# A change to a kernel

A Trainium2 kernel in Tile. Each change is traced through the code before it is run; then its result is given, and at the end why.

## The inputs

From the reference program:

~~~python
D_MODEL = 1024
BATCH = 1
SEQ = 512
DEPTH = 2
HEAD_DIM = 64
ROT_DIM = HEAD_DIM // 4
ROPE_THETA = 500000.0
NORM_EPS = 1e-6
NEG_INF = -1e30
Q_BLOCK = 128
NSA_HEADS = 8
NSA_GROUPS = 2
NSA_HPG = NSA_HEADS // NSA_GROUPS
CMP_LEN = 32
CMP_STRIDE = 16
CMP_HIDDEN = 256
SLC_LEN = 64
SLC_TOPN = 8
WINDOW = 256
SB_HEADS = 8
GLA_HEADS = 4
GLA_DK = 64
GLA_DV = 128
GLA_RANK = 16
GLA_TAU = 16.0
GLA_CHUNK = 64
FOX_HEADS = 8
BRANCH_WIDTH = 512
N_BRANCH = 4
D_FF = 4 * D_MODEL
NSA_QW = NSA_HEADS * HEAD_DIM
NSA_KVW = NSA_GROUPS * HEAD_DIM
SB_W = SB_HEADS * HEAD_DIM
FOX_W = FOX_HEADS * HEAD_DIM
SPLITS = (NSA_QW, NSA_KVW, NSA_KVW, NSA_KVW, NSA_KVW, NSA_KVW, NSA_KVW, NSA_HEADS * 3,
          SB_W, SB_W, SB_W,
          GLA_HEADS * GLA_DK, GLA_HEADS * GLA_DK, GLA_HEADS * GLA_DV, GLA_RANK, GLA_HEADS * GLA_DV,
          FOX_W, FOX_W, FOX_W, FOX_HEADS,
          N_BRANCH * D_MODEL)
D_IN = sum(SPLITS)
kernel_name = 'hybrid_nsa_sb_gla_fox_block'
def setup_inputs(seed: int = 0) -> dict:
    key = jax.random.key(seed)
    ks = jax.random.split(key, 21)
    L = DEPTH
    def nrm(k, shape, scale):
        return jax.random.normal(k, shape, jnp.float32) * scale
    x = nrm(ks[0], (BATCH, SEQ, D_MODEL), 1.0)
    offset = jax.random.randint(ks[1], (BATCH, 1), 0, 4096, dtype=jnp.int32)
    positions = jnp.arange(SEQ, dtype=jnp.int32)[None, :] + offset
    return {
        'x': x,
        'positions': positions,
        'norm_mix': 1.0 + nrm(ks[2], (L, D_MODEL), 0.02),
        'w_in': nrm(ks[3], (L, D_MODEL, D_IN), D_MODEL ** -0.5),
        'b_gate': nrm(ks[4], (L, N_BRANCH * D_MODEL), 0.02),
        'nsa_cmp_pos_k': nrm(ks[5], (L, CMP_LEN, HEAD_DIM), 0.1),
        'nsa_cmp_pos_v': nrm(ks[6], (L, CMP_LEN, HEAD_DIM), 0.1),
        'nsa_cmp_wk1': nrm(ks[7], (L, CMP_LEN * HEAD_DIM, CMP_HIDDEN), (CMP_LEN * HEAD_DIM) ** -0.5),
        'nsa_cmp_wk2': nrm(ks[8], (L, CMP_HIDDEN, HEAD_DIM), CMP_HIDDEN ** -0.5),
        'nsa_cmp_wv1': nrm(ks[9], (L, CMP_LEN * HEAD_DIM, CMP_HIDDEN), (CMP_LEN * HEAD_DIM) ** -0.5),
        'nsa_cmp_wv2': nrm(ks[10], (L, CMP_HIDDEN, HEAD_DIM), CMP_HIDDEN ** -0.5),
        'gla_w_alpha': nrm(ks[11], (L, GLA_RANK, GLA_HEADS * GLA_DK), GLA_RANK ** -0.5),
        'gla_b_alpha': nrm(ks[12], (L, GLA_HEADS * GLA_DK), 0.1),
        'gla_norm': 1.0 + nrm(ks[13], (L, GLA_DV), 0.02),
        'fox_b_f': 2.0 + nrm(ks[14], (L, FOX_HEADS), 0.1),
        'w_branch': nrm(ks[15], (L, N_BRANCH, BRANCH_WIDTH, D_MODEL), BRANCH_WIDTH ** -0.5),
        'w_out': nrm(ks[16], (L, D_MODEL, D_MODEL), D_MODEL ** -0.5),
        'norm_ff': 1.0 + nrm(ks[17], (L, D_MODEL), 0.02),
        'w_ff1': nrm(ks[18], (L, D_MODEL, D_FF), D_MODEL ** -0.5),
        'w_ff2': nrm(ks[19], (L, D_FF, D_MODEL), D_FF ** -0.5),
        'norm_final': 1.0 + nrm(ks[20], (D_MODEL,), 0.02),
    }
def setup_inputs(seed=0):
    import zlib
    import numpy as np
    out = dict(_drawn_inputs(seed))
    spreads = {}
    factors = {'b_gate': 8.0,
     'nsa_cmp_pos_k': 38.438,
     'nsa_cmp_pos_v': 2.834,
     'gla_b_alpha': 3.258,
     'gla_norm': 6.758,
     'fox_b_f': 20.978,
     'norm_final': 8.802,
     'norm_ff': 3.177}
    for name, (base, spread) in spreads.items():
        noise = np.random.default_rng([zlib.crc32(name.encode()), seed]).standard_normal(out[name].shape)
        drawn = base * np.exp(spread * noise) if base else spread * noise
        out[name] = jnp.asarray(drawn.astype(out[name].dtype))
    for name, factor in factors.items():
        out[name] = (out[name] * factor).astype(out[name].dtype)
    return out
~~~

## The kernel

This version passes the check below. Parts that the changes do not touch are left out, as marked.

~~~python
import sys
import numpy as np
import concourse.bass as bass
import concourse.tile as tile
from concourse import mybir
F32 = mybir.dt.float32
F32R = mybir.dt.float32r
I32 = mybir.dt.int32
BF16 = mybir.dt.bfloat16
AF = mybir.ActivationFunctionType
OP = mybir.AluOpType
AX = mybir.AxisListType.X
PSUM = bass.MemoryType.PSUM
DRAM = bass.MemoryType.DRAM
P = 128
S = 512
D = 1024
KT = 8
EPS = 1e-6
NEG = -1.0e30
MAGIC = 12582912.0
TWO_PI_A = 6.28125
TWO_PI_B = 0.001934051513671875
TWO_PI_C = 1.2556659646e-06
HPI = 1.5707963267948966
PI = 3.1415925
LN_SET = "natural_log_exp_and_others"
C_GMIX, C_GFF, C_BG, C_BA, C_GN, C_BF, C_PEK, C_PEV = 0, 8, 16, 48, 50, 51, 52, 68
C_GF = 84
NSMALL = 92
K_ID, K_INV, K_NI, K_ONE = 0, 128, 129, 137
K_U, K_MC, K_MF, K_B2 = 0, 128, 256, 384
NCONST = 137 + 128
GLA_LEVELS = (64, 32, 16, 8, 4, 2)
def fb(ap):
    return ap.bitcast(F32)
class Dual:
    def __init__(self, f, r):
        self._f, self._r, self.live = f, r, True
    @property
    def f(self):
        assert self.live
        return self._f
    def __getitem__(self, i):
        assert self.live
        return self._r[i]
class Kern:
    def __init__(self, tc, A, out, depth, dbg=None):
        self.tc, self.nc, self.A, self.out, self.depth = tc, tc.nc, A, out, depth
        self.dbg = dbg or {}
        self.pools = []
        self.trace = None
        self.dma_low = False
        self.cidx = 0
    TAGS = dict(wh=(2, 1024), yh=(5, 512), gt=(2, 512), v2=(4, 512), v3=(4, 768), A=(5, 512), Q1=(3, 512),
                Q2=(2, 512), m=(2, 512), r=(3, 512), p=(4, 512), sh=(3, 512), sm=(5, 64), sx=(6, 16), ng=(4,
                32), bc=(6, 1), rb=(1, 512), rt=(1, 4), hid=(1, 256), qk=(3, 512), G=(2, 512))
    def t(self, tag, cols=512, dt=F32, parts=P):
        bufs, mx = self.TAGS[tag]
        assert cols <= mx
        self.n = getattr(self, "n", 0) + 1
        return self.sb.tile([parts, cols], dt, name=f"{tag}_{self.n}", tag=tag, bufs=bufs)
    DUAL = dict(wr=(3, 1024), yl=(6, 512), e=(6, 512))
    def duals(self):
        nc = self.nc
        total = sum(n * c * 4 for n, c in self.DUAL.values())
        base = (nc.sbuf_base + 31) // 32 * 32
        self.arena = nc.alloc_sbuf_tensor("arena", [P, total // 4], F32)
        self.ring = {}
        for tag, (n, c) in self.DUAL.items():
            bufs = []
            for i in range(n):
                f = nc.alloc_sbuf_tensor_at(f"{tag}{i}f", [P, c], F32, offset=base)
                r = nc.alloc_sbuf_tensor_at(f"{tag}{i}r", [P, c], F32R, offset=base)
                bufs.append([f, r, None])
                base += c * 4
            self.ring[tag] = [0, bufs]
    def tr(self, tag):
        return self.dual(tag) if tag in self.DUAL else self.t(tag, 512, F32R)
    def dual(self, tag):
        r = self.ring[tag]
        b = r[1][r[0] % len(r[1])]
        r[0] += 1
        if b[2] is not None:
            b[2].live = False
        b[2] = Dual(b[0], b[1])
        return b[2]
    def ps(self, tag, cols=512):
        self.n = getattr(self, "n", 0) + 1
        return self.pp.tile([P, cols], F32, name=f"p{tag}_{self.n}", tag="ps" + tag,
                            bufs=self.BANKS[tag])
    def const(self, name, shape, dt=F32):
        return self.cp.tile(shape, dt, name=name, bufs=1)
    def mm(self, o, l, r, start, stop=True):
        i = self.nc.tensor.matmul(o, l, r, start=start, stop=stop, skip_group_check=True)
        if self.trace is not None:
            f = sys._getframe(1)
            b = f.f_back
            self.trace[i.ins.name] = f"{f.f_code.co_name}:{f.f_lineno}<{b.f_code.co_name}:{b.f_lineno} c{self.cidx}"
    def debug(self, name, ap, part=None):
        if name in self.dbg:
            dst = self.dbg[name]
            self.nc.sync.dma_start(dst if part is None else dst[part], ap)
    BANKS = dict(d=2, s=6)
    HI = 2000
    def hi(self):
        return self.tc.high_priority(self.HI)
    def build(self):
        tc = self.tc
        self.duals()
        with tc.tile_pool(name="cp", bufs=1) as cp, tc.tile_pool(name="sb", bufs=1) as sb, \
                tc.tile_pool(name="pp", bufs=1, space=PSUM) as pp, \
                tc.tile_pool(name="dr", bufs=1, space=DRAM) as dr:
            self.cp, self.sb, self.pp, self.dr = cp, sb, pp, dr
            self.xs = dr.tile([P, KT, S], F32, name="xs")
            with self.tc.high_priority(5000):
                self.load_small(0)
            with self.tc.high_priority(3000):
                x = self.load_x(self.A["x"])
            self.setup()
            for l in range(self.depth):
                x = self.layer(l, x)
            self.final(x)
    def load_x(self, src):
        x = []
        for k in range(KT):
            xk = self.sb.tile([P, S], F32, name=f"x{k}", tag=f"mx{k}", bufs=1)
            self.nc.sync.dma_start(xk[:], src[:, k, :])
            x.append(xk)
        return x
    def load_small(self, l):
        self.small = self.sb.tile([P, NSMALL], F32, name="small", tag="small", bufs=1)
        self.nc.sync.dma_start(self.small[:], self.A["small"][l])
    def setup(self):
        nc, A = self.nc, self.A
# ... lines 136 to 146 left out
    def setup_more(self):
        nc, A, cst = self.nc, self.A, self.cst
# ... lines 149 to 151 left out
        nc.vector.tensor_copy(maskc[:], cs2[:, K_MC:K_MC + P])
        nc.vector.tensor_copy(maskf[:], cs2[:, K_MF:K_MF + P])
        self.maskc, self.maskf = maskc[:], maskf[:]
        U8 = mybir.dt.uint8
        mask2 = self.const("mask2", [P, P], U8)
        nc.vector.tensor_copy(mask2[:], cs2[:, K_B2:K_B2 + P])
        self.mask2 = mask2[:]
        ng = 64 + 256 * (len(GLA_LEVELS) - 1)
        self.gm = self.const("gm", [P, ng], U8)
        for c0 in (0, 704):
            st = self.t("v3", 704, I32)
            n = min(704, ng - c0)
            nc.sync.dma_start(st[:, 0:n], A["gm"][:, c0:c0 + n])
            nc.vector.tensor_copy(self.gm[:, c0:c0 + n], st[:, 0:n])
        self.cmpno = self.const("cmpno", [P, S], U8)
        self.rmask = self.const("rmask", [P, S], U8)
        for d, n in ((self.cmpno, "cmp"), (self.rmask, "rmask")):
            st = self.t("r", S, I32)
            nc.sync.dma_start(st[:], A[n])
            nc.vector.tensor_copy(d[:], st[:])
        self.B = []
        for i in range(4):
            b = self.const(f"B{i}", [P, S], F32R)
            nc.gpsimd.memset(fb(b[:]), 0.0)
            if i < 2:
                nc.gpsimd.memset(fb(b[64:96, :]), -1.0)
            else:
                nc.gpsimd.memset(fb(b[96:128, :]), -1.0)
            self.B.append(b)
        self.KC, self.VC = [], []
        for i in range(2):
            v = self.const(f"VC{i}", [P, P])
            k = self.const(f"KC{i}", [P, 192])
            nc.gpsimd.memset(v[:], 0.0)
            nc.gpsimd.memset(k[:], 0.0)
            self.VC.append(v)
            self.KC.append(k)
        posi = self.t("m", S, I32)
        nc.sync.dma_start(posi[:], A["pos"][0:1, :].to_broadcast([P, S]))
        ang = self.t("p")
        nc.vector.tensor_copy(ang[:], posi[:])
        nc.vector.tensor_scalar(ang[:], ang[:], cst[:, K_INV:K_INV + 1], None, OP.mult)
        n = self.t("p")
        nc.vector.tensor_scalar(n[:], ang[:], 1.0 / (2 * np.pi), MAGIC, OP.mult, OP.add)
        nc.vector.tensor_scalar(n[:], n[:], -MAGIC, None, OP.add)
        for c in (TWO_PI_A, TWO_PI_B, TWO_PI_C):
            nc.vector.scalar_tensor_tensor(ang[:], n[:], -c, ang[:], OP.mult, OP.add)
        nc.vector.tensor_scalar(ang[:], ang[:], -PI, PI, OP.max, OP.min)
        self.Sn = self.const("Sn", [P, S])
        self.Cn = self.const("Cn", [P, S])
        nc.scalar.activation(self.Sn[:], ang[:], AF.Sin)
        nc.scalar.activation(n[:], ang[:], AF.Abs)
        nc.vector.tensor_scalar(n[:], n[:], -1.0, HPI, OP.mult, OP.add)
        last = nc.scalar.activation(self.Cn[:], n[:], AF.Sin)
        self.Sc = self.const("Sc", [P, 32])
        self.Cc = self.const("Cc", [P, 32])
        for d, s in ((self.Sc, self.Sn), (self.Cc, self.Cn)):
            nc.vector.memset(d[:], 0.0)
            nc.vector.tensor_copy(d[:, 0:31], s[:, 31:S:16])
        self.back_to_exp(last)
    def back_to_exp(self, last):
        with self.tc.high_priority():
            ld = self.nc.scalar.preload_act_table_set(LN_SET)
        self.order(last, ld)
    def order(self, a, b):
        self.tc.add_manual_dep(b.ins, a.ins.name,
                               mybir.DependencyInfo(mybir.DependencyClass.NoSync, mybir.DependencyReason.DATA),
                               reason="table order")
    def sp(self, l, c, n=1, rows=slice(0, P)):
        return self.small[rows, c:c + n]
    def chunk(self, split=True, dma_low=False):
        nc = self.nc
        i = self.cidx
        self.cidx += 1
        with self.tc.high_priority(4000 if i == 0 else 2000):
            raw = self.dual("wr")
            nc.sync.dma_start(raw.f[:], self.A["w"][i])
            if not split:
                return raw.f[:]
            wh = self.t("wh", 1024, F32R)
            nc.scalar.activation(wh[:], raw.f[:], AF.Copy)
            if dma_low:
                nc.scalar.activation(raw[:], fb(wh[:]), AF.Copy, scale=-1.0)
                nc.gpsimd.dma_start(raw[:], self.A["w"][i].bitcast(F32R), accum_op=OP.add)
            else:
                nc.vector.tensor_sub(raw[:], raw.f[:], fb(wh[:]))
        return wh, raw
    def mtile(self, xh, xl):
        wh, wl = self.chunk(dma_low=self.dma_low)
        o = self.ps(self.dtag)
        n = len(xh)
        for k in range(n):
            s = slice(k * P, (k + 1) * P)
            self.mm(o[:], wh[:, s], xh[k][:], k == 0, False)
            self.mm(o[:], wl[:, s], xh[k][:], False, False)
            self.mm(o[:], wh[:, s], xl[k][:], False, k == n - 1)
        return o
    def mhalves(self, xh, xl):
        wh, wl = self.chunk(dma_low=self.dma_low)
        for h in range(2):
            t = slice(h * 256, h * 256 + 256)
            o = self.ps(self.dtag, 256)
            for k in range(KT):
                s = slice(k * P, (k + 1) * P)
                self.mm(o[:], wh[:, s], xh[k][:, t], k == 0, False)
                self.mm(o[:], wl[:, s], xh[k][:, t], False, False)
                self.mm(o[:], wh[:, s], xl[k][:, t], False, k == KT - 1)
            yield o, t
    def vproducts(self, bank):
        acc = [self.ps(bank) for _ in range(2)]
        for half in range(2):
            wh, wl = self.chunk()
            for k in range(4):
                for t in range(4):
                    o = acc[t // 2][:, (t % 2) * 256:(t % 2) * 256 + 256]
                    kk = half * 4 + k
                    s = slice(k * 256, (k + 1) * 256)
                    ts = slice(t * P, (t + 1) * P)
                    self.mm(o, self.hh[kk][:, ts], wh[:, s], kk == 0 and t % 2 == 0, False)
                    self.mm(o, self.hl[kk][:, ts], wh[:, s], False, False)
                    self.mm(o, self.hh[kk][:, ts], wl[:, s], False, kk == 7)
        return acc
    def vtiles(self, evac, acc=None):
        acc = acc or self.vproducts("d")
        with self.hi():
            for t in range(4):
                evac(t, acc[t // 2][:, (t % 2) * 256:(t % 2) * 256 + 256])
    def rms(self, x, bank, early, in_psum=False):
        nc = self.nc
        acc = self.t("m")
        add = nc.vector.tensor_add if early else nc.gpsimd.tensor_add
        for k in range(KT):
            if k == 0:
                nc.scalar.activation(acc[:], x[k][:], AF.Square)
            else:
                sq = self.t("p")
                nc.scalar.activation(sq[:], x[k][:], AF.Square)
                add(acc[:], acc[:], sq[:])
        ss = self.ps(bank)
        for t in range(4):
            self.mm(ss[:, t:t + 1], acc[:, t * P:(t + 1) * P], self.ones[:, 0:1], t == 0)
        r = self.t("rt", 4)
        nc.vector.tensor_scalar(r[:], ss[:, 0:4], 1.0 / D, EPS, OP.mult, OP.add)
        nc.gpsimd.tensor_tensor(r[:], r[:], self.mhalf[:], OP.pow)
        dg = self.t("m")
        nc.vector.tensor_tensor(dg[:].rearrange("p (a b) -> p a b", a=4),
                                self.ident.unsqueeze(1).to_broadcast([P, 4, P]),
                                r[:].unsqueeze(2).to_broadcast([P, 4, P]), OP.mult)
        pb = self.ps(bank)
        self.mm(pb[:], self.ones, dg[:], True)
        if in_psum:
            return pb, r
        rb = self.t("rb")
        nc.scalar.activation(rb[:], pb[:], AF.Copy)
        return rb, r
    def hsplit(self, k):
        hh = self.sb.tile([P, S], F32R, name=f"hh{k}", tag=f"hh{k}", bufs=1)
        hl = self.sb.tile([P, S], F32R, name=f"hl{k}", tag=f"hl{k}", bufs=1)
        return hh, hl
    def norm_split(self, x, gcol):
        nc = self.nc
        HH, HL = [], []
        for k in range(KT):
            hh, hl = self.hsplit(k)
            g = gcol[:, k:k + 1]
            nc.scalar.activation(hh[:], x[k][:], AF.Copy, scale=g)
            nc.vector.scalar_tensor_tensor(hl[:], x[k][:], g, fb(hh[:]), OP.mult, OP.subtract)
            HH.append(hh)
            HL.append(hl)
        return HH, HL
    def scaled(self, dst, o, scale=1.0):
        with self.hi():
            self.nc.vector.scalar_tensor_tensor(dst, o, scale, self.rb[0:o.shape[0], :], OP.mult, OP.mult)
    def final(self, x):
        nc = self.nc
        g = self.sp(self.l, C_GF, 8)
        acc = self.t("m")
        for k in range(KT - 1):
            sq = acc if k == 0 else self.t("p")
            nc.scalar.activation(sq[:], x[k][:], AF.Square)
            if k > 0:
                nc.vector.tensor_add(acc[:], acc[:], sq[:])
            nc.scalar.activation(x[k][:], x[k][:], AF.Copy, scale=g[:, k:k + 1])
        k = KT - 1
        for h in range(2):
            H = slice(h * 256, h * 256 + 256)
            with self.hi():
# ... lines 339 to 342 left out
                for t in range(2):
                    self.mm(ss[:, 256 + t:257 + t], sq[:, t * P:(t + 1) * P], self.ones[:, 0:1], t == 0)
                nc.scalar.activation(x[k][:, H], x[k][:, H], AF.Copy, scale=g[:, k:k + 1])
                r = self.t("rt", 2)
                nc.vector.tensor_scalar(r[:], ss[:, 256:258], 1.0 / D, EPS, OP.mult, OP.add)
                nc.gpsimd.tensor_tensor(r[:], r[:], self.mhalf[:, 0:2], OP.pow)
                dg = self.t("r", 256)
                nc.vector.tensor_tensor(dg[:].rearrange("p (a b) -> p a b", a=2),
                                        self.ident.unsqueeze(1).to_broadcast([P, 2, P]),
                                        r[:].unsqueeze(2).to_broadcast([P, 2, P]), OP.mult)
                rb = ss[:, 0:256]
                self.mm(rb, self.ones, dg[:], True)
            for k2 in range(4):
                o = self.t("p")
                for b in range(2):
                    nc.vector.tensor_mul(o[:, b * 256:b * 256 + 256], x[2 * k2 + b][:, H], rb)
                nc.sync.dma_start(self.out[:, 2 * k2:2 * k2 + 2, H], o[:].rearrange("p (a b) -> p a b", a=2))
    def layer(self, l, x):
        nc = self.nc
        self.l = l
        if l > 0:
            self.load_small(l)
        self.hh, self.hl = self.norm_split(x, self.sp(l, C_GMIX, 8))
        p0 = self.tc.cur_priority
        acc = [self.vproducts("s") for _ in range(2)]
        with self.tc.high_priority(self.tc.cur_priority - p0):
            self.rb, self.rt = self.rms(x, "d", l == 0)
        if l == 0:
            self.setup_more()
        else:
            for k in range(KT):
                nc.sync.dma_start(self.xs[:, k, :], x[k][:])
        for c in range(2):
            self.sb_v(c, acc[c])
        self.dtag = "d"
        self.mixed, self.begun = None, set()
        self.y, self.Ab, self.st, self.cd, self.gg, self.V = {}, [None] * 4, {}, {}, {}, {}
        gens = {}
        for it in MIXERS:
            f = getattr(self, it[0])
            if it[0] in STEPS:
                g = gens.get(it[:-1])
                if g is None:
                    g = gens[it[:-1]] = f(*it[1:-1])
                next(g, None)
            else:
                f(*it[1:])
        assert all(next(g, self) is self for g in gens.values())
        self.dtag = "s"
        rtags = ["yh"] * 5 + ["yl"] * 6 + ["e"] * 5
        rtags2 = ["v3"] * 4 + ["v2"] * 4 + ["A"] * 5 + ["sh"] * 3
        HH, HL = [], []
        for k in range(KT):
            hh, hl = self.tr(rtags2[k]), self.tr(rtags2[k + 8])
            nc.scalar.activation(hh[:], self.mixed[k][:], AF.Copy)
            nc.vector.tensor_sub(hl[:], self.mixed[k][:], fb(hh[:]))
            HH.append(hh)
            HL.append(hl)
        x = self.load_x(self.A["x"] if l == 0 else self.xs)
        for m in range(KT):
            o = self.mtile(HH, HL)
            nc.vector.tensor_add(x[m][:], x[m][:], o[:])
        self.hh, self.hl = self.norm_split(x, self.sp(l, C_GFF, 8))
        self.rb, self.rt = self.rms(x, "d", False)
        for g in range(4):
            tags = rtags if g % 2 == 0 else rtags2
            RH, RL = [], []
            for m in range(8):
                o = self.mtile(self.hh, self.hl)
                r = self.t("p")
                with self.hi():
                    nc.vector.scalar_tensor_tensor(r[:], o[:], 0.0, self.rb[:], OP.max, OP.mult)
                nc.scalar.activation(r[:], r[:], AF.Square)
                rh, rl = self.tr(tags[2 * m]), self.tr(tags[2 * m + 1])
                nc.scalar.activation(rh[:], r[:], AF.Copy)
                nc.vector.tensor_sub(rl[:], r[:], fb(rh[:]))
                RH.append(rh)
                RL.append(rl)
            self.dma_low = True
            for m in range(KT):
                last = l == self.depth - 1 and g == 3 and m == KT - 1
                for o, h in self.mhalves(RH, RL) if last else ((self.mtile(RH, RL), slice(0, S)),):
                    nc.vector.tensor_add(x[m][:, h], x[m][:, h], o[:])
            self.dma_low = False
        return x
    def ysplit(self, y):
        nc = self.nc
        yh = self.t("yh", 512, F32R)
        nc.scalar.activation(yh[:], y.f[:], AF.Copy)
        nc.vector.tensor_sub(y[:], y.f[:], fb(yh[:]))
        return yh, y
    def sigmoid(self, z):
        nc = self.nc
        nc.scalar.activation(z, z, AF.Exp, scale=-1.0)
        nc.scalar.activation(z, z, AF.Ln, bias=1.0)
        nc.scalar.activation(z, z, AF.Exp, scale=-1.0)
    def branch(self, n, qt):
        nc = self.nc
        yh, yl = [a for a, _ in self.y[n]], [b for _, b in self.y[n]]
        if qt == 0:
            for i in range(4):
                self.debug(f"y{n}", fb(yh[i][:]), i)
        if self.mixed is None:
            self.mixed = [self.sb.tile([P, S], F32, name=f"mixed{k}", tag=f"mx{k}", bufs=1) for k in range(KT)]
        gt = []
        for i in range(2):
            m = qt * 2 + i
            o = self.mtile(self.hh, self.hl)
            g = self.t("gt")
            self.scaled(g[:], o[:])
            nc.vector.tensor_scalar(g[:], g[:], self.sp(self.l, C_BG + n * 8 + m), -44.0, OP.add, OP.max)
            self.sigmoid(g[:])
            gt.append(g)
        wh, wl = self.chunk()
        new = qt not in self.begun
        self.begun.add(qt)
        for j in range(2):
            m = qt * 2 + j
            o = self.ps("d")
            for k in range(4):
                s = slice(k * 256 + j * P, k * 256 + j * P + P)
                self.mm(o[:], wh[:, s], yh[k][:], k == 0, False)
                self.mm(o[:], wl[:, s], yh[k][:], False, False)
                self.mm(o[:], wh[:, s], yl[k][:], False, k == 3)
            g = gt[j][:]
            with self.hi():
                nc.vector.tensor_mul(self.mixed[m][:] if new else g, o[:], g)
            if not new:
                nc.gpsimd.tensor_add(self.mixed[m][:], self.mixed[m][:], g)
    def qk_pair(self, b_tiles=None):
        nc = self.nc
        q32, k32 = self.t("qk"), self.t("qk")
        self.scaled(q32[:], self.mtile(self.hh, self.hl)[:], 0.125)
        self.scaled(k32[:], self.mtile(self.hh, self.hl)[:])
        out = []
        for b in range(2):
            rr, ro = slice(b * 64, b * 64 + 64), slice(64 - b * 64, 128 - b * 64)
            A, Q1, Q2 = (self.t(x, 512, F32R) for x in ("A", "Q1", "Q2"))
            self.kstack(k32[rr, :], A, None if b_tiles is None else b_tiles[b], b)
            nc.scalar.activation(Q1[rr, :], q32[rr, :], AF.Copy)
            nc.vector.tensor_copy(Q1[ro, :], q32[rr, :])
            d = rr if b_tiles is None else slice(0, 64)
            nc.vector.tensor_sub(Q2[d, :], q32[rr, :], fb(Q1[rr, :]))
            out.append((A, Q1, Q2))
        return out
    def kstack(self, k, A, B, b):
        nc = self.nc
        rr, ro = slice(b * 64, b * 64 + 64), slice(64 - b * 64, 128 - b * 64)
        nc.scalar.activation(A[rr, :], k, AF.Copy)
        nc.vector.tensor_sub(A[ro, :], k, fb(A[rr, :]))
        if B is not None:
            nc.vector.tensor_copy(B[0:64, :], k)
    def regions(self, S3, win):
        w0 = 384 if win else 512
        return [(S3[0][:, 0:w0], 0), (S3[1][:, 0:384], P), (S3[2][:, 0:256], 256), (S3[2][:, 256:512], 256)]
    def pass1(self, A, Q1, win=False):
        S3 = [self.ps("s") for _ in range(3)]
        for j, (o, q0) in enumerate(self.regions(S3, win)):
            self.mm(o, A[:, j * P:(j + 1) * P], Q1[:, q0:q0 + o.shape[1]], j < 3)
        return S3
    def pass2(self, S3, B, Q2, kr, win=False):
        for j, (o, q0) in enumerate(self.regions(S3, win)):
            self.mm(o, B[kr, j * P:(j + 1) * P], Q2[kr, q0:q0 + o.shape[1]], False)
    def rowmax(self, S3, dst, win, negc=None):
        nc = self.nc
        M = self.t("m")
        dg = [S3[0][:, 0:P], S3[1][:, 0:P], S3[2][:, 0:P], S3[2][:, 384:512]]
        for j in range(4):
# ... lines 511 to 513 left out
            else:
                nc.vector.scalar_tensor_tensor(ms, dg[j], negc[j], self.maskc, OP.add, OP.add)
        if win:
            F = self.t("r", 256)
# ... lines 518 to 523 left out
        for j, (o, q0) in enumerate(offs):
# ... lines 525 to 527 left out
            else:
                nc.vector.scalar_tensor_tensor(ms, o, negc[j], ms, OP.add, OP.max)
        R = self.t("sx", 16)
        nc.vector.tensor_reduce(R[:], M[:].rearrange("p (a b) -> p a b", b=32), axis=AX, op=OP.max, apply_transpose=True)
        R4 = self.t("sm", 64, parts=32)
        r4 = R4[:].rearrange("p (a b) -> p a b", b=4)
        for i in range(4):
            nc.gpsimd.tensor_copy(r4[:, :, i], R[32 * i:32 * i + 32, :])
        m = self.t("sx", 16, parts=32)
        nc.vector.tensor_reduce(m[:], r4, axis=AX, op=OP.max)
# ... lines 538 to 540 left out
    def probs(self, S3, win=False, bias=None, strict=False):
# ... lines 542 to 547 left out
        for j, (s, q0, tl) in enumerate(srcs):
# ... lines 549 to 551 left out
            nc.scalar.activation(d, s, AF.Exp, **kw)
            nc.gpsimd.affine_select(d[:, 0:P], d[:, 0:P], [[1, P]], OP.is_gt if strict else OP.is_ge, 0.0,
                                    base=0, channel_multiplier=-1)
            if win and j < 2:
                nc.gpsimd.affine_select(d[:, 256:384], d[:, 256:384], [[-1, P]], OP.is_gt, 0.0,
                                        base=0, channel_multiplier=1)
            out.append((d, q0))
        return out
    def pv(self, o, V, pr, start=True):
        for j, (p, q0) in enumerate(pr):
            self.mm(o[:, q0:q0 + p.shape[1]], V[j], p, j == 0 and start)
    def recip(self, s, rows):
        nc = self.nc
        r = self.t("r")
        nc.scalar.activation(r[rows, :], s, AF.Ln)
        nc.scalar.activation(r[rows, :], r[rows, :], AF.Exp, scale=-1.0)
        return r
    def v_plain(self, tag, c):
        if c == 0:
            self.V[tag] = [self.t(tag, 512) for _ in range(4)]
        V, nc = self.V[tag], self.nc
        self.vtiles(lambda t, o: nc.scalar.activation(V[t][:, c * 256:c * 256 + 256], o, AF.Copy,
                                                      scale=self.rt[:, t:t + 1]))
    def sb_v(self, c, acc):
        nc = self.nc
        if c == 0:
            self.vsb = {}
        def ev(t, o):
            v = self.sb.tile([P, S], F32R, name=f"vs{t}{c}", tag=f"mx{2 * t + c}", bufs=1)
            v4 = v[:].rearrange("p (h b) -> p h b", h=4)
            o4 = o.rearrange("p (h b) -> p h b", h=4)
            r = self.rt[:, t:t + 1]
            nc.scalar.activation(v4[:, :, 0:64], o4, AF.Copy, scale=r)
            nc.vector.scalar_tensor_tensor(v4[:, :, 64:128], o4, r, fb(v4[:, :, 0:64]), OP.mult, OP.subtract)
            self.vsb[t, c] = v
        self.vtiles(ev, acc)
    def sb_qk(self, i):
        self.st[1, i] = self.qk_pair()
    def sb_att(self, i):
        nc, st = self.nc, self.st[1, i]
        y = self.dual("yl")
        W = (512, 512, 256)
        for b in range(2):
# ... lines 595 to 598 left out
            E = [self.dual("e") for _ in range(3)]
# ... lines 600 to 606 left out
            F = [e.f for e in E]
            for n in range(3):
                e, s = F[n][:, 0:W[n]], S3[n][:, 0:W[n]]
                nc.scalar.activation(e, s, AF.Abs)
                nc.scalar.activation(e, e, AF.Exp, scale=-1.0)
                nc.scalar.activation(e, e, AF.Ln, bias=1.0)
                nc.vector.scalar_tensor_tensor(e, s, 0.0, e, OP.max, OP.add)
            yield
            def strict():
                for q in (3, 2, 0, 1):
                    d = at(F, q)[:, q * P:(q + 1) * P]
                    nc.gpsimd.affine_select(d, d, [[-1, P]], OP.is_gt, 0.0, base=0, channel_multiplier=1)
            strict()
            for q in (3, 2, 0, 1):
                c = at(F, q)[:, ::-1]
                nc.vector.tensor_tensor_scan(c, self.ones[:, 0:1].to_broadcast([P, (q + 1) * P]), c, 0.0, OP.mult, OP.add)
            for n in range(3):
                e = F[n][:, 0:W[n]]
# ... lines 625 to 634 left out
            H = []
            for n in range(3):
                hh = self.t("sh", 512, F32R)
                nc.scalar.activation(hh[:, 0:W[n]], S3[n][:, 0:W[n]], AF.Copy)
                nc.vector.tensor_sub(E[n][:, 0:W[n]], S3[n][:, 0:W[n]], fb(hh[:, 0:W[n]]))
                H.append(hh)
            yield
# ... lines 642 to 647 left out
            r = self.t("r")
            nc.scalar.activation(r[rr, :], o[64:128, :], AF.Copy)
            nc.vector.tensor_add(y.f[rr, :], o[0:64, :], r[rr, :])
            if b == 0:
                yield
        self.y.setdefault(1, []).append(self.ysplit(y))
    def vpair_evac(self, V, pair0):
        nc = self.nc
        def ev(t, o):
            v = V[t][:, pair0 * 192:(pair0 + 2) * 192].rearrange("p (a b) -> p a b", b=192)
            s = o.rearrange("p (a b) -> p a b", b=128)
            nc.scalar.activation(v[:, :, 0:64], s[:, :, 0:64], AF.Copy, scale=self.rt[:, t:t + 1])
            nc.scalar.activation(v[:, :, 128:192], s[:, :, 64:128], AF.Copy, scale=self.rt[:, t:t + 1])
            nc.gpsimd.memset(v[:, :, 64:128], 1.0)
        return ev
    def fox_v(self, c):
        if c == 0:
            self.vfox = [self.t("v3", 768) for _ in range(4)]
        self.vtiles(self.vpair_evac(self.vfox, 2 * c))
    def small_proj(self):
        nc = self.nc
        o = self.mtile(self.hh, self.hl)
        self.smallp = self.sb.tile([P, S], F32, name="smallp", tag="smallp", bufs=1)
        self.scaled(self.smallp[:], o[:])
        R = slice(64, 72)
        z = self.smallp[R, :]
        nc.vector.tensor_scalar(z, z, self.sp(self.l, C_BF, 1, R), None, OP.add)
        e = self.t("m")
        self.logsig(z, e[R, :])
        c = self.t("m")
        nc.vector.tensor_tensor_scan(c[R, :], self.ones[R, 0:1].to_broadcast([8, S]), e[R, :], 0.0, OP.mult, OP.add)
        pc = self.ps("s")
        for j in range(4):
# ... lines 681 to 686 left out
        self.gd = self.dr.tile([24, S], F32, name="gd", tag="gd", bufs=2)
        nc.sync.dma_start(self.gd[:], g)
    def fox_qk(self, i):
        self.st[3, i] = self.qk_pair(self.B)
    def fox(self, i):
# ... lines 692 to 709 left out
        self.y.setdefault(3, []).append(self.ysplit(y))
    def rope(self, o, scale, r=None):
        nc = self.nc
        x = self.t("qk")
        r = x if r is None else r
        self.scaled(x[:], o[:], scale)
        s = self.t("qk")
        nc.vector.stream_shuffle(s[:], x[:], list(range(8, 16)) + list(range(0, 8)) + list(range(16, 32)))
        nc.gpsimd.tensor_mul(s[:], s[:], self.Sn[:])
        nc.vector.tensor_mul(r[:], x[:], self.Cn[:])
        nc.vector.tensor_add(r[:], r[:], s[:])
        return r
    def compress_in(self, pecol):
# ... lines 723 to 726 left out
        for hf in range(2):
# ... lines 728 to 733 left out
            for g in range(2):
                nc.gpsimd.tensor_copy(d[:, :, g * 32 + 31], self.sp(self.l, pecol + hf * 8, 8))
            out.append(d)
        return out
    def cmp_in(self, i):
        if i == 0:
            self.load_wsm(0)
            self.hid = self.t("hid", 256)
        self.cd[i] = self.compress_in((C_PEK, C_PEV)[i])
    def cmp_step(self, i, c):
        nc, d = self.nc, self.cd[i]
        w = self.chunk(False).rearrange("p (l m) -> p l m", l=4)
        o = self.ps("d", 128)
        hv = o[:].rearrange("p (t c) -> p t c", t=2)
# ... lines 748 to 757 left out
        if c == 3:
            for t in range(2):
                ht = self.hid[:, i * 128 + t * 64:i * 128 + t * 64 + 64]
                bc = self.t("bc", 1)
                nc.vector.tensor_copy(bc[:], ht[:, 31:32])
                nc.vector.tensor_scalar(ht, ht, bc[:], None, OP.add)
    def load_wsm(self, i):
        self.wsm = self.sb.tile([P, 256], F32, name=f"wsm{i}", tag="wsm", bufs=1)
        self.nc.sync.dma_start(self.wsm[:], self.A["wsm"][self.l, i])
    def nsa_k(self, i):
        kr = self.rope(self.mtile(self.hh, self.hl), 1.0)
        for g in range(2):
            A = self.t("A", 512, F32R)
            self.kstack(kr[g * 64:g * 64 + 64, :], A, self.B[2 * i + g], g)
            self.Ab[2 * i + g] = A
    def nsa_v(self):
        self.vnsa = [self.t("v2", 512) for _ in range(4)]
        self.vtiles(self.vpair_evac(self.vnsa, 0))
    def nsa_q(self, i):
        if i == 0:
            self.q, self.yn = [], [None] * 4
        self.q.append(self.rope(self.mtile(self.hh, self.hl), 0.125, self.dual("e").f))
    def cmp_out(self):
        nc, hid = self.nc, self.hid
        u = self.t("m", 256)
        nc.scalar.activation(u[:], hid[:], AF.Square)
        nc.vector.tensor_scalar(u[:], u[:], 0.044715, 1.0, OP.mult, OP.add)
        nc.vector.tensor_mul(u[:], u[:], hid[:])
        nc.vector.tensor_scalar(u[:], u[:], 1.5957691216057308, -44.0, OP.mult, OP.max)
# ... lines 787 to 795 left out
        kx = self.t("sm", 64)
        nc.scalar.activation(kx[:], kp[:], AF.Copy)
        ksh = self.t("sm", 64)
        nc.vector.stream_shuffle(ksh[:], kx[:], list(range(8, 16)) + list(range(0, 8)) + list(range(16, 32)))
# ... lines 800 to 805 left out
        for t in range(2):
            for g in range(2):
                nc.gpsimd.tensor_copy(hr5[:, t, g], g4[:, 1, t, g * 32:g * 32 + 32].unsqueeze(1).to_broadcast([P, 4, 32]))
        for g in range(2):
            K = self.KC[g]
# ... lines 811 to 819 left out
    def gate_rows(self, pi, br):
        gb = self.t("G")
        for b in range(2):
            r = (2 * pi + b) * 3 + br
            self.nc.sync.dma_start(gb[b * 64:b * 64 + 64, :], self.gd[r:r + 1, :].to_broadcast([64, S]))
        return gb
    def nsa(self, pi):
        nc = self.nc
        g, q, Ab, V = pi // 2, self.q, self.Ab, self.vnsa
        if True:
            G = [self.gate_rows(pi, 1 + br) for br in range(2)]
            add = self.yn[pi] is not None
            y = self.yn[pi] = self.yn[pi] or self.dual("yl")
            for b in range(2):
# ... lines 834 to 836 left out
                Q1, Q2 = self.t("Q1", 512, F32R), self.t("Q2", 512, F32R)
                nc.scalar.activation(Q1[rr, :], qx, AF.Copy)
                nc.vector.tensor_copy(Q1[ro, :], qx)
                nc.vector.tensor_sub(Q2[0:64, :], qx, fb(Q1[rr, :]))
                for br in range(2):
                    win = br == 1
# ... lines 843 to 850 left out
                    r = self.recip(o[slice(64 - g * 64, 128 - g * 64), :], rr)
                    nc.gpsimd.tensor_mul(r[rr, :], r[rr, :], G[br][rr, :])
                    if br == 0 and not add:
                        nc.vector.tensor_mul(y.f[rr, :], o[od, :], r[rr, :])
                    else:
                        nc.vector.tensor_mul(r[rr, :], o[od, :], r[rr, :])
                        nc.gpsimd.tensor_add(y.f[rr, :], y.f[rr, :], r[rr, :])
                    if not (b and br):
                        yield
        if add:
            self.nsa_done(pi)
    def nsa_done(self, pi):
        self.y.setdefault(0, [None] * 4)[pi] = self.ysplit(self.yn[pi])
    def nsa_cmp(self, g):
        nc, q = self.nc, self.q
        sc = self.ps("s")
        self.mm(sc[:], self.KC[g][:, 64:192], q[2 * g][:], True, False)
        self.mm(sc[:], self.KC[g][:, 0:128], q[2 * g + 1][:], False, True)
        T = self.t("m")
        nc.vector.transpose(T[:], sc[:])
        T3 = T[:].rearrange("p (a b) -> p a b", b=32)
        nc.vector.scalar_tensor_tensor(T[:], self.cmpno[:], NEG, T[:], OP.mult, OP.add)
        mx = self.t("sx", 16)
        nc.vector.tensor_reduce(mx[:], T3, axis=AX, op=OP.max)
# ... lines 875 to 877 left out
        sm = self.t("sx", 16)
        nc.vector.tensor_reduce(sm[:], T3, axis=AX, op=OP.add)
        nc.vector.tensor_scalar(sm[:], sm[:], 0.5, None, OP.max)
        nc.vector.reciprocal(sm[:], sm[:])
# ... lines 882 to 884 left out
        for pi in (2 * g, 2 * g + 1):
            yield
            G = self.gate_rows(pi, 0)
            oc = self.ps("s")
            pr = slice(64 * (pi % 2), 64 * (pi % 2) + 64)
            self.mm(oc[:], self.VC[g][pr, :], Pc[pr, :], True)
            y = self.yn[pi]
            if y is None:
# ... lines 893 to 898 left out
    def gla_v(self, c):
        self.v_plain("v3", c)
        self.vgla = self.V["v3"]
    def gla_x(self, n, i):
        if n == 0 and i == 0:
            self.gq, self.gk, self.gb = [], [], []
        o = self.mtile(self.hh, self.hl)
        x = self.dual("e").f
        self.scaled(x[:], o[:], 1.0 if n else 0.125)
        (self.gk if n else self.gq).append(x)
    def gla_b(self, i):
        nc, l, b = self.nc, self.l, self.gb
        if i == 0:
            self.load_wsm(1)
        if True:
            o = self.ps("s")
            self.mm(o[:], self.wsm[32:48, i * P:(i + 1) * P], self.smallp[32:48, :], True)
            z = self.t("m")
            nc.vector.tensor_scalar(z[:], o[:], self.sp(l, C_BA + i), None, OP.add)
            self.logsig(z[:], z[:])
            nc.vector.tensor_scalar(z[:], z[:], 1.0 / 16.0, -80.0, OP.mult, OP.max)
            bb = self.t("qk")
            nc.vector.tensor_tensor_scan(bb[:], self.rmask[:], z[:], 0.0, OP.mult, OP.add)
            b.append(bb)
    def gla_gate(self, j):
        nc = self.nc
        o = self.mtile(self.hh, self.hl)
        g = self.t("sh")
        self.scaled(g[:], o[:])
        u = self.t("m")
        self.logsig(g[:], u[:])
        nc.scalar.activation(u[:], u[:], AF.Exp)
        nc.gpsimd.tensor_mul(g[:], g[:], u[:])
        self.gg[j] = g
    def gla(self, i):
# ... lines 934 to 937 left out
        if True:
            QZ = [self.t("G") for _ in range(2)]
            for z in QZ:
                nc.gpsimd.memset(z[:], 0.0)
            b3 = c64(b[i][:])
            tot = self.t("sx", 8)
            nc.vector.tensor_copy(tot[:], b3[:, :, 63])
            F = self.t("sx", 16)
# ... lines 946 to 977 left out
            for rr in hr:
                a, c = self.ps("s"), self.ps("s")
                self.mm(a[:, 0:P], w1[rr, 0:P], w1[rr, P:256], True)
                self.mm(a[:, P:384], w2[rr, 0:P], w2[rr, 256:512], False)
                self.mm(c[:, 0:256], w2[rr, P:256], w2[rr, 256:512], True)
                self.mm(c[:, 256:384], w1[rr, 256:384], w1[rr, 384:512], False)
                oa, oc = self.t("A", 384), self.t("A", 384)
                nc.scalar.activation(oa[:], a[:, 0:384], AF.Copy)
                nc.scalar.activation(oc[:], c[:, 0:384], AF.Copy)
                offd.append((oa, oc))
            yield
# ... lines 989 to 992 left out
            nc.scalar.activation(qe[:], d[:], AF.Exp)
            nc.scalar.activation(ke[:], d[:], AF.Exp, scale=-1.0)
            nc.vector.tensor_mul(qe[:], qe[:], q[i][:])
            nc.vector.tensor_mul(ke[:], ke[:], k[i][:])
# ... lines 997 to 1005 left out
            for li, hf in enumerate(GLA_LEVELS):
# ... lines 1007 to 1010 left out
                if hf == 64:
                    kt = k64
                    for hh, rr in enumerate(hr):
                        nc.scalar.activation(qz[rr, hh * 256:hh * 256 + 256].rearrange("p (n t) -> p n t", t=64),
                                             v4(q64[:])[rr, :, 1, :], AF.Copy)
                else:
                    e = self.t("p")
# ... lines 1018 to 1041 left out
            for hh in range(2):
# ... lines 1043 to 1046 left out
                o = self.ps("s")
                self.mm(o[:, P:512], V[0][:, vs], oa[:], True)
                self.mm(o[:, 0:P], V[0][:, vs], at[:, 0:P], False)
                self.mm(o[:, P:256], V[1][:, vs], at[:, P:256], False)
# ... lines 1051 to 1056 left out
                ss = self.ps("s")
                self.mm(ss[:], self.ones, sq[:], True)
                r = self.t("r")
                nc.scalar.activation(r[:], ss[:], AF.Ln, bias=self.eps[:], scale=1.0 / P)
                nc.scalar.activation(r[:], r[:], AF.Exp, scale=-0.5)
                y = self.dual("e")
                nc.vector.tensor_mul(y.f[:], o[:], r[:])
                nc.vector.scalar_tensor_tensor(y.f[:], y.f[:], self.sp(l, C_GN), gate[hh][:], OP.mult, OP.mult)
                ys.append(self.ysplit(y))
    def logsig(self, z, out):
        nc = self.nc
        e = self.t("r")
        r = e[z.start_partition():z.start_partition() + z.shape[0], :]
        nc.scalar.activation(r, z, AF.Abs)
        nc.scalar.activation(r, r, AF.Exp, scale=-1.0)
        nc.scalar.activation(r, r, AF.Ln, bias=1.0)
        nc.vector.scalar_tensor_tensor(out, z, 0.0, r, OP.min, OP.subtract)
def _kxm(w, c0):
    k = w.shape[0] // P
    return w[:, c0:c0 + P].reshape(k, P, P).transpose(1, 0, 2).reshape(P, k * P)
def _cols(w, cols):
    z = np.zeros((w.shape[0], P), w.dtype)
    for dst, src, n in cols:
        z[:, dst:dst + n] = w[:, src:src + n]
    return z
STEPS = dict(sb_att=8, fox=4, nsa=8, nsa_cmp=3, gla=11)
MIXERS = [tuple(int(a) if a.isdigit() else a for a in w.split(".")) for w in """
# ... lines 1084 to 1097 left out
branch.2.1 branch.2.0 branch.2.2 branch.2.3
""".split()]
def weight_stream(inp, l):
    w = inp["w_in"][l]
    out = []
    mt = lambda c: out.append(_kxm(w, c))
    def vt(cols, halves=(0, 1)):
        for half in halves:
            out.append(w[half * 512:(half + 1) * 512][:, cols].reshape(4, P, 256).transpose(1, 0, 2).reshape(P, 1024))
# ... lines 1107 to 1110 left out
    def branch(n, qt):
        for i in range(2):
            mt(5936 + n * 1024 + (qt * 2 + i) * P)
        c = qt * 256
        out.append(inp["w_branch"][l][n][:, c:c + 256].reshape(4, P, 256).transpose(1, 0, 2).reshape(P, 1024))
    def qk(q0, k0, i):
        mt(q0 + i * P)
        mt(k0 + i * P)
# ... lines 1119 to 1140 left out
def constants():
# ... lines 1142 to 1159 left out
    for li, h in enumerate(GLA_LEVELS):
# ... lines 1161 to 1163 left out
        else:
            g[:, 64 + (li - 1) * 256:64 + li * 256] = np.tile(mk, (1, 4))
    return c, c2, g, cmp
def host_arrays(inp, depth):
# ... lines 1168 to 1191 left out
    f["rmask"] = np.tile((np.arange(S) % 64 != 0).astype(np.int32), (P, 1))
    return f
DEPTH = 2
def kernel(**inputs):
# ... lines 1196 to 1199 left out
    A = {k: nc.dram_tensor(f"in_{k}", v.shape, mybir.dt.from_np(v.dtype), kind="ExternalInput").ap()
         for k, v in arrays.items()}
    out = nc.dram_tensor("out_y", (P, KT, S), F32, kind="ExternalOutput").ap()
    with tile.TileContext(nc, schedule_with_timeline_sim=True) as tc:
        Kern(tc, A, out, DEPTH).build()
    r = run_bass_kernel_spmd(nc, [{f"in_{k}": v for k, v in arrays.items()}], core_ids=[0])
# ... lines 1206 to 1208 left out
~~~

## The check

Each version is built for the chip and then run in the instruction-level simulator with its race detector on. The run must end, and the outputs must be finite and agree with the reference within bounds. A version can fail by a data race, a semaphore race, a deadlock, NaN or inf, wrong values, a read of memory that it has not written, or a refusal by the build. The simulator fills memory that was never written with NaN and refuses most reads of bytes that still belong to an earlier tile. Tile gives a tile its slot at its first write; tiles of one tag take their slots in the order in which the code first writes them, while other ready work may be reordered; a deadlock over slots is found when the kernel is built.

## Change 1, to the kernel above

~~~diff
--- before.py
+++ after.py
@@ -50,7 +50,6 @@
         self.dbg = dbg or {}
         self.pools = []
         self.trace = None
-        self.dma_low = False
         self.cidx = 0
     TAGS = dict(wh=(2, 1024), yh=(5, 512), gt=(2, 512), v2=(4, 512), v3=(4, 768), A=(5, 512), Q1=(3, 512),
                 Q2=(2, 512), m=(2, 512), r=(3, 512), p=(4, 512), sh=(3, 512), sm=(5, 64), sx=(6, 16), ng=(4,
@@ -219,7 +218,7 @@
                                reason="table order")
     def sp(self, l, c, n=1, rows=slice(0, P)):
         return self.small[rows, c:c + n]
-    def chunk(self, split=True, dma_low=False):
+    def chunk(self, split=True):
         nc = self.nc
         i = self.cidx
         self.cidx += 1
@@ -230,14 +229,11 @@
                 return raw.f[:]
             wh = self.t("wh", 1024, F32R)
             nc.scalar.activation(wh[:], raw.f[:], AF.Copy)
-            if dma_low:
-                nc.scalar.activation(raw[:], fb(wh[:]), AF.Copy, scale=-1.0)
-                nc.gpsimd.dma_start(raw[:], self.A["w"][i].bitcast(F32R), accum_op=OP.add)
-            else:
-                nc.vector.tensor_sub(raw[:], raw.f[:], fb(wh[:]))
+            nc.scalar.activation(raw[:], fb(wh[:]), AF.Copy, scale=-1.0)
+            nc.gpsimd.dma_start(raw[:], self.A["w"][i].bitcast(F32R), accum_op=OP.add)
         return wh, raw
     def mtile(self, xh, xl):
-        wh, wl = self.chunk(dma_low=self.dma_low)
+        wh, wl = self.chunk()
         o = self.ps(self.dtag)
         n = len(xh)
         for k in range(n):
@@ -247,7 +243,7 @@
             self.mm(o[:], wh[:, s], xl[k][:], False, k == n - 1)
         return o
     def mhalves(self, xh, xl):
-        wh, wl = self.chunk(dma_low=self.dma_low)
+        wh, wl = self.chunk()
         for h in range(2):
             t = slice(h * 256, h * 256 + 256)
             o = self.ps(self.dtag, 256)
@@ -418,12 +414,10 @@
                 nc.vector.tensor_sub(rl[:], r[:], fb(rh[:]))
                 RH.append(rh)
                 RL.append(rl)
-            self.dma_low = True
             for m in range(KT):
                 last = l == self.depth - 1 and g == 3 and m == KT - 1
                 for o, h in self.mhalves(RH, RL) if last else ((self.mtile(RH, RL), slice(0, S)),):
                     nc.vector.tensor_add(x[m][:, h], x[m][:, h], o[:])
-            self.dma_low = False
         return x
     def ysplit(self, y):
         nc = self.nc
~~~

### Trace

1. The hunks, in order.
   - `__init__`: the attribute `self.dma_low` goes.
   - `chunk`: the parameter `dma_low` goes.
   - `chunk` body: the `nc.vector.tensor_sub(raw[:], raw.f[:], fb(wh[:]))` arm goes. Every split chunk now runs a second ScalarE Copy with `scale=-1.0` into `raw[:]`, then a GpSimd-queue accumulating DMA from `self.A["w"][i]`. Buffers: ring `wr` (3 × 1024 fp32) and tag `wh` (2 × 1024).
   - `mtile`, `mhalves`: plain `self.chunk()`.
   - `layer`: the two assignments of `self.dma_low` go.

2. Names. Is anything still reading `self.dma_low` or passing `dma_low=`? The printed callers are `mtile`, `mhalves`, `vproducts` (`self.chunk()`), `branch` (`self.chunk()`) and `cmp_step` (`self.chunk(False)`). None passes the keyword now. `cmp_step` binds `split=False`, the first positional, which did not move. Several method bodies are partly left out, but no printed line keeps the name.

3. Which calls change? In the code before, the DMA arm ran for the second half of each FFN group: 4 groups × 8 chunks per layer, 64 over two layers. Now it also runs for the V products, all q/k/gate projections, the branch products, the output projection and the first FFN half. `vproducts("s")` runs first, so chunk 0 at priority 4000 already takes the new arm.

4. Index. `i = self.cidx` is taken before the increment, and both DMAs use `self.A["w"][i]`. For chunk 0 both read row 0, for chunk 1 row 1, and for the last both read the last row. In `vproducts` a row is `[128, 1024]` viewed as four 256-wide pieces, in `mtile` as eight 128-wide pieces. The layout plays no part, since source and destination are both [128, 1024] and elementwise.

5. Values. Follow one element: `raw.f = w`; `wh = round_r(w)`; `raw = -wh`, exact because `wh` is already a rounded F32R value and negation keeps its mantissa; then `raw += w` gives `w - wh`. The removed line computed `w - wh` into the same F32R view. Does `.bitcast(F32R)` on the source drop the low bits of w, leaving zero? The Trainium skill's DMA page states that a float32r source is read as float32, so w arrives whole and the residual survives. The sign is right, and the accumulation happens once per chunk. This matters more here than in FFN2, because q/k products feed the exp, yet the operand stays the same residual up to rounding far below the main term.

6. Legality. Accumulating DMA is SWDGE only, and a float32r destination counts as a cast, also SWDGE only, by the same page. The issue is on `nc.gpsimd`, source DRAM, destination SBUF, 128 partitions, 4096 contiguous bytes each, no element named twice. The second Copy is ScalarE SBUF to SBUF with an immediate scale. Both instructions ran in this form in the FFN, with the same shapes and dtypes.

7. Ordering inside one chunk. Chain for chunk 0, slot `wr0`: sync DMA writes `raw.f`; ScalarE reads `raw.f` and writes `wh`; ScalarE reads `wh` and overwrites `raw[:]`; GpSimd DMA reads and writes `raw[:]`; TensorE reads `wl`. The accumulate must see the finished `-wh`, and TensorE the finished sum. `raw.f` and `raw[:]` are two handles at one offset, so are accesses through different handles joined? Every chunk already depends on this: the sync DMA writes the f handle, and the removed subtract wrote the r handle, which TensorE then read. The framework's access history makes these RAW, WAR and WAW edges, each turned into a semaphore wait. The write of `-wh` over bytes the first Copy read is on ScalarE too, and it depends on `wh` from that Copy, so its RAW wait covers the WAR.

8. Ring reuse. Slots go 0, 1, 2, 0. Chunk 3's sync DMA writes `wr0` after chunk 0's accumulate and its matmul reads. The matmuls wait for the full accumulate and the new DMA waits for the matmuls. Could the load and an old accumulate overlap, the hazard the DMA page warns of for accumulates? Only if the matmul wait were absent, and it is the ordinary WAR edge on `wl`. In `vproducts` the last reader of `wl` is `kk==7, t==3`, in `branch` it is `j==1, k==3`; each consumes the whole buffer before the slot comes round. The `live` flag: `raw.f` is read only within `chunk` for split chunks, and `wl` only before the slot comes round, so no stale assertion fires.

9. Mixed neighbours. `cmp_step` takes a slot without splitting and TensorE reads it as fp32. Its sync load may follow a slot last filled by an accumulate. The same transition, accumulate then sync load, occurred between FFN groups and at the entry of layer 1, with the same writer and reader kinds.

10. Slots and deadlock. Does the new arm create a wait on a tile slot? It allocates nothing: `wh` keeps 2 buffers and is first written by the same Copy. Its readers gain the negating Copy and lose the subtract. The accumulate needs `raw` and the sync load's completion, nothing from a later Pool instruction. A Pool queue holding `gpsimd.tensor_add` of `rms`, or a memset, ahead of it is ordered by the scheduler from ready work. None of those needs a later chunk's weights before its own inputs exist: the first `rms` of layer 0 uses VectorE adds (`early`), and later ones read x only. No cycle appears.

11. ScalarE tables. The added Copy falls among Sin activations of `setup_more` and Exp/Ln elsewhere. The Trainium skill's ScalarE page says copy is filler in every set, so no wrong-table result and no disturbance of `back_to_exp`'s ordering.

12. Space and queues. SBUF does not grow. Descriptors: about 128 rows of 4 KiB per DMA, as in the 64 earlier instances. VectorE in two-port modes can delay SWDGE descriptor writing, which costs time and not correctness. Removing `tensor_sub` removes VectorE work, and no other line used its wait.

13. Weighing. The riskiest new access is the accumulate `nc.gpsimd.dma_start(raw[:], ..., accum_op=OP.add)` in the attention projections. It is closed by the ScalarE write of the same `raw[:]` before it, the matmul read of `wl` after it, and the full-precision read of the float32r source. Nothing reached a race, hang, refusal or wrong value. The left-out lines and simulator numerics leave a small doubt. The forecast is that the version passes, with more DMA and ScalarE work.

Verdict before the run: it passes the check (chance of passing: 90 in 100).

### Result

The version passed the check. It also gave the right result on a Trainium2 chip.

## Why change 1 passed

A near version read memory that it had not written, or went out of bounds:

~~~text
RuntimeError: Attempt to read data for sbuf tensor wr2r_60 (id: 12) accessed memory that's potentially conflicting with
  - wr2f_59 (line 73, 
~~~

From that version to this one:

~~~diff
--- before.py
+++ after.py
@@ -51,5 +51,4 @@
         self.pools = []
         self.trace = None
-        self.dma_low = False
         self.cidx = 0
     TAGS = dict(wh=(2, 1024), yh=(5, 512), gt=(2, 512), v2=(4, 512), v3=(4, 768), A=(5, 512), Q1=(3, 512),
@@ -220,5 +219,5 @@
     def sp(self, l, c, n=1, rows=slice(0, P)):
         return self.small[rows, c:c + n]
-    def chunk(self, split=True, dma_low=False):
+    def chunk(self, split=True):
         nc = self.nc
         i = self.cidx
@@ -231,12 +230,9 @@
             wh = self.t("wh", 1024, F32R)
             nc.scalar.activation(wh[:], raw.f[:], AF.Copy)
-            if dma_low:
-                nc.scalar.activation(raw.f[:], fb(wh[:]), AF.Copy, scale=-1.0)
-                nc.gpsimd.dma_start(raw.f[:], self.A["w"][i], accum_op=OP.add)
-            else:
-                nc.vector.tensor_sub(raw[:], raw.f[:], fb(wh[:]))
+            nc.scalar.activation(raw[:], fb(wh[:]), AF.Copy, scale=-1.0)
+            nc.gpsimd.dma_start(raw[:], self.A["w"][i].bitcast(F32R), accum_op=OP.add)
         return wh, raw
     def mtile(self, xh, xl):
-        wh, wl = self.chunk(dma_low=self.dma_low)
+        wh, wl = self.chunk()
         o = self.ps(self.dtag)
         n = len(xh)
@@ -248,5 +244,5 @@
         return o
     def mhalves(self, xh, xl):
-        wh, wl = self.chunk(dma_low=self.dma_low)
+        wh, wl = self.chunk()
         for h in range(2):
             t = slice(h * 256, h * 256 + 256)
@@ -419,10 +415,8 @@
                 RH.append(rh)
                 RL.append(rl)
-            self.dma_low = True
             for m in range(KT):
                 last = l == self.depth - 1 and g == 3 and m == KT - 1
                 for o, h in self.mhalves(RH, RL) if last else ((self.mtile(RH, RL), slice(0, S)),):
                     nc.vector.tensor_add(x[m][:, h], x[m][:, h], o[:])
-            self.dma_low = False
         return x
     def ysplit(self, y):
~~~

The checker ties bytes to the handle through which they were last written. `dual` gives one slot two handles at the same offset, F32 (`raw.f`) and F32R (`raw[:]`), and most reads through one handle of bytes last written through the other are refused. The check text supplies the general rule, and the message shows it applied to these two names.

In the near version the residual of the chunks under `dma_low`, those of FFN2, was written by `nc.scalar.activation(raw.f[:], fb(wh[:]), AF.Copy, scale=-1.0)` and `nc.gpsimd.dma_start(raw.f[:], self.A["w"][i], accum_op=OP.add)`, both through F32. `chunk` returns `raw` as `wl`, and `wl[:, s]` goes through `Dual.__getitem__`, which yields F32R. The message reports that pair: a read of `wr2r_60` against `wr2f_59`. The reader is likely the `wl` matmul; the message is cut off before naming it.

Here the load writes F32 and the first Copy reads `raw.f[:]`. The negating Copy then writes `raw[:]`, and the accumulate, which reads its destination, uses `raw[:]` with `.bitcast(F32R)` on the source. The matmul reads F32R, so each read uses the handle of the last write. The unsplit path loads and reads `raw.f` alone.

The value stays `w - wh`, since the DMA page says a float32r source is read as float32. The near version on a chip: not run.

The trace in hindsight. Step 7 decided it: it asked about the two handles, but answered only for ordering and never tested which handle each read uses, which is what the near version broke. Its "Every chunk already depends on this" is false: before the change the subtract wrote the r handle only in split chunks outside the 64 of FFN2, and `cmp_step` chunks never wrote it. Those 64 are covered by `raw[:]` in the old DMA arm.

Step 8 says of `vproducts` that "the last reader of `wl` is `kk==7, t==3`". That holds for half 1; half 0 has its own chunk and ends at `kk==3, t==3`.

Step 9's "with the same writer and reader kinds" is not right for `cmp_step`: the loads that followed an accumulate before the change, between FFN groups and at the entry of layer 1, were for split chunks, whose `raw.f` is read by ScalarE and VectorE, while TensorE reads the `cmp_step` load through F32. That load still writes and is read through the same handle.

The result settles steps 5, 6 and 10 for this version: value, legality and slots. Doubts over left-out lines gave no failure.

To carry over. When a change moves or rewrites accesses to a buffer that has an F32 and an F32R handle at one offset, check for each read, an accumulating DMA's read of its destination included, that the last write of those bytes went through the same handle.
